# MLP up-projection: the seven-product weight group moves from activation chunks 12–15 to chunks 8–11, with quad order, engine schedules and waits reworked

A Trainium2 kernel in raw Bass, reviewed for correctness before it was run.

## The reference

~~~python
import math
import jax, jax.numpy as jnp
from jax import lax
import numpy as np
D_MODEL = 2048
BATCH = 1
SEQ = 256
DEPTH = 2
N_A = DEPTH // 2
N_B = DEPTH - N_A
DA_HEADS = 8
DA_HEAD_DIM = 128
DA_ROT = DA_HEAD_DIM // 4
DA_QKV = 3 * DA_HEADS * 2 * DA_HEAD_DIM
MLA_HEADS = 16
Q_LORA = 384
KV_LORA = 512
QK_NOPE = 128
QK_ROPE = 64
V_DIM = 128
D_FF = 4 * D_MODEL
ROPE_THETA = 500000.0
Q_BLOCK = 128
NORM_EPS = 1e-6
SUBLN_EPS = 1e-5
kernel_name = "yoco_diffattn_mla_hybrid"
def rms_norm(x, g, eps=NORM_EPS):
    xf = x.astype(jnp.float32)
    y = xf * lax.rsqrt(jnp.mean(xf * xf, axis=-1, keepdims=True) + eps)
    return (y * g.astype(jnp.float32)).astype(x.dtype)
def rope_cos_sin(positions, rot_dim, dtype):
    inv = ROPE_THETA ** (-jnp.arange(0, rot_dim, 2, dtype=jnp.float32) / rot_dim)
    ang = positions.astype(jnp.float32)[..., None] * inv
    return jnp.cos(ang).astype(dtype), jnp.sin(ang).astype(dtype)
def apply_rope(x, cos, sin):
    x1, x2 = jnp.split(x, 2, axis=-1)
    return jnp.concatenate([x1 * cos - x2 * sin, x2 * cos + x1 * sin], axis=-1)
def partial_rope(x, cos, sin, rot):
    return jnp.concatenate([apply_rope(x[..., :rot], cos, sin), x[..., rot:]], axis=-1)
def to_blocks(t):
    B, S = t.shape[:2]
    return jnp.moveaxis(t.reshape((B, S // Q_BLOCK, Q_BLOCK) + t.shape[2:]), 1, 0)
def from_blocks(t):
    t = jnp.moveaxis(t, 0, 1)
    return t.reshape((t.shape[0], t.shape[1] * t.shape[2]) + t.shape[3:])
def causal_softmax(s, blk_idx, seq):
    q_pos = blk_idx * Q_BLOCK + jnp.arange(Q_BLOCK)
    mask = jnp.arange(seq)[None, :] <= q_pos[:, None]
    return jax.nn.softmax(jnp.where(mask, s, -jnp.inf), axis=-1)
def diff_attention_core(q1, q2, k1, k2, v, lam):
    S = q1.shape[1]
    scale = DA_HEAD_DIM ** -0.5
    def block(args):
        qa, qb, i = args
        s1 = jnp.einsum('bqhd,bkhd->bhqk', qa, k1, preferred_element_type=jnp.float32) * scale
        s2 = jnp.einsum('bqhd,bkhd->bhqk', qb, k2, preferred_element_type=jnp.float32) * scale
        a = causal_softmax(s1, i, S) - lam * causal_softmax(s2, i, S)
        return jnp.einsum('bhqk,bkhe->bqhe', a.astype(v.dtype), v)
    out = lax.map(block, (to_blocks(q1), to_blocks(q2), jnp.arange(S // Q_BLOCK)))
    return from_blocks(out)
def diff_attention(h, w_qkv, lam_vecs, subln_g, w_o, cos, sin, layer_idx):
    B, S, _ = h.shape
    n_qk = DA_HEADS * 2 * DA_HEAD_DIM
    q, k, v = jnp.split(h @ w_qkv, [n_qk, 2 * n_qk], axis=-1)
    c, s_ = cos[:, :, None, :], sin[:, :, None, :]
    q = partial_rope(q.reshape(B, S, 2 * DA_HEADS, DA_HEAD_DIM), c, s_, DA_ROT)
    k = partial_rope(k.reshape(B, S, 2 * DA_HEADS, DA_HEAD_DIM), c, s_, DA_ROT)
    q = q.reshape(B, S, DA_HEADS, 2, DA_HEAD_DIM)
    k = k.reshape(B, S, DA_HEADS, 2, DA_HEAD_DIM)
    v = v.reshape(B, S, DA_HEADS, 2 * DA_HEAD_DIM)
    lam_init = 0.8 - 0.6 * math.exp(-0.3 * layer_idx)
    lv = lam_vecs.astype(jnp.float32)
    lam = jnp.exp(jnp.sum(lv[0] * lv[1])) - jnp.exp(jnp.sum(lv[2] * lv[3])) + lam_init
    o = diff_attention_core(q[..., 0, :], q[..., 1, :], k[..., 0, :], k[..., 1, :], v, lam)
    o = rms_norm(o, subln_g, eps=SUBLN_EPS) * (1.0 - lam_init)
    return o.reshape(B, S, DA_HEADS * 2 * DA_HEAD_DIM) @ w_o
def shared_latent_kv(x, kv_in_norm_g, w_dkv, kv_norm_g, w_ukv, cos, sin):
    B, S, _ = x.shape
    kv_a = rms_norm(x, kv_in_norm_g) @ w_dkv
    c_kv = rms_norm(kv_a[..., :KV_LORA], kv_norm_g)
    k_rope = apply_rope(kv_a[..., KV_LORA:], cos, sin)
    kv = (c_kv @ w_ukv).reshape(B, S, MLA_HEADS, QK_NOPE + V_DIM)
    return kv[..., :QK_NOPE], k_rope, kv[..., QK_NOPE:]
def mla_core(q_nope, q_rope, k_nope, k_rope, v):
    S = q_nope.shape[1]
    scale = (QK_NOPE + QK_ROPE) ** -0.5
    def block(args):
        qn, qr, i = args
        s = (jnp.einsum('bqhd,bkhd->bhqk', qn, k_nope, preferred_element_type=jnp.float32)
             + jnp.einsum('bqhr,bkr->bhqk', qr, k_rope, preferred_element_type=jnp.float32)) * scale
        p = causal_softmax(s, i, S)
        return jnp.einsum('bhqk,bkhd->bqhd', p.astype(v.dtype), v)
    out = lax.map(block, (to_blocks(q_nope), to_blocks(q_rope), jnp.arange(S // Q_BLOCK)))
    return from_blocks(out)
def mla_attention(h, w_dq, q_norm_g, w_uq, w_o, k_nope, k_rope, v, cos, sin):
    B, S, _ = h.shape
    cq = rms_norm(h @ w_dq, q_norm_g)
    q = (cq @ w_uq).reshape(B, S, MLA_HEADS, QK_NOPE + QK_ROPE)
    q_rope = apply_rope(q[..., QK_NOPE:], cos[:, :, None, :], sin[:, :, None, :])
    o = mla_core(q[..., :QK_NOPE], q_rope, k_nope, k_rope, v)
    return o.reshape(B, S, MLA_HEADS * V_DIM) @ w_o
def sq_relu_mlp(h, w_up, w_down):
    return jnp.square(jax.nn.relu(h @ w_up)) @ w_down
def setup_inputs(seed: int = 0) -> dict:
    key = jax.random.key(seed)
    ks = jax.random.split(key, 24)
    f32 = jnp.float32
    def w(k, shape, fan_in):
        return jax.random.normal(k, shape, f32) * (fan_in ** -0.5)
    def gain(k, shape):
        return 1.0 + 0.02 * jax.random.normal(k, shape, f32)
    return {
        "x": jax.random.normal(ks[0], (BATCH, SEQ, D_MODEL), f32),
        "positions": jnp.broadcast_to(jnp.arange(SEQ, dtype=jnp.int32), (BATCH, SEQ)),
        "a_norm_g": gain(ks[1], (N_A, D_MODEL)),
        "a_w_qkv": w(ks[2], (N_A, D_MODEL, DA_QKV), D_MODEL),
        "a_lambda": 0.1 * jax.random.normal(ks[3], (N_A, 4, DA_HEAD_DIM), f32),
        "a_subln_g": gain(ks[4], (N_A, 2 * DA_HEAD_DIM)),
        "a_w_o": w(ks[5], (N_A, DA_HEADS * 2 * DA_HEAD_DIM, D_MODEL), DA_HEADS * 2 * DA_HEAD_DIM),
        "kv_in_norm_g": gain(ks[6], (D_MODEL,)),
        "w_dkv": w(ks[7], (D_MODEL, KV_LORA + QK_ROPE), D_MODEL),
        "kv_norm_g": gain(ks[8], (KV_LORA,)),
        "w_ukv": w(ks[9], (KV_LORA, MLA_HEADS * (QK_NOPE + V_DIM)), KV_LORA),
        "b_norm_g": gain(ks[10], (N_B, D_MODEL)),
        "b_w_dq": w(ks[11], (N_B, D_MODEL, Q_LORA), D_MODEL),
        "b_q_norm_g": gain(ks[12], (N_B, Q_LORA)),
        "b_w_uq": w(ks[13], (N_B, Q_LORA, MLA_HEADS * (QK_NOPE + QK_ROPE)), Q_LORA),
        "b_w_o": w(ks[14], (N_B, MLA_HEADS * V_DIM, D_MODEL), MLA_HEADS * V_DIM),
        "mlp_norm_g": gain(ks[15], (DEPTH, D_MODEL)),
        "w_up": w(ks[16], (DEPTH, D_MODEL, D_FF), D_MODEL),
        "w_down": w(ks[17], (DEPTH, D_FF, D_MODEL), D_FF),
        "final_norm_g": gain(ks[18], (D_MODEL,)),
    }
def reference(x, positions, a_norm_g, a_w_qkv, a_lambda, a_subln_g, a_w_o,
              kv_in_norm_g, w_dkv, kv_norm_g, w_ukv,
              b_norm_g, b_w_dq, b_q_norm_g, b_w_uq, b_w_o,
              mlp_norm_g, w_up, w_down, final_norm_g):
    cos_a, sin_a = rope_cos_sin(positions, DA_ROT, x.dtype)
    cos_b, sin_b = rope_cos_sin(positions, QK_ROPE, x.dtype)
    k_nope = k_rope = v = None
    for l in range(DEPTH):
        if l < N_A:
            x = x + diff_attention(rms_norm(x, a_norm_g[l]), a_w_qkv[l], a_lambda[l],
                                   a_subln_g[l], a_w_o[l], cos_a, sin_a, l)
        else:
            j = l - N_A
            if j == 0:
                k_nope, k_rope, v = shared_latent_kv(x, kv_in_norm_g, w_dkv, kv_norm_g,
                                                     w_ukv, cos_b, sin_b)
            x = x + mla_attention(rms_norm(x, b_norm_g[j]), b_w_dq[j], b_q_norm_g[j],
                                  b_w_uq[j], b_w_o[j], k_nope, k_rope, v, cos_b, sin_b)
        x = x + sq_relu_mlp(rms_norm(x, mlp_norm_g[l]), w_up[l], w_down[l])
    return rms_norm(x, final_norm_g)
_drawn_inputs = setup_inputs
def setup_inputs(seed=0):
    import zlib
    import numpy as np
    out = dict(_drawn_inputs(seed))
    spreads = {}
    factors = {'a_subln_g': 4.101,
     'kv_in_norm_g': 8.0,
     'kv_norm_g': 8.0,
     'b_norm_g': 8.0,
     'b_q_norm_g': 8.0,
     'mlp_norm_g': 2.714,
     'final_norm_g': 2.868}
    for name, (base, spread) in spreads.items():
        noise = np.random.default_rng([zlib.crc32(name.encode()), seed]).standard_normal(out[name].shape)
        drawn = base * np.exp(spread * noise) if base else spread * noise
        out[name] = __import__('jax').numpy.asarray(drawn.astype(out[name].dtype))
    for name, factor in factors.items():
        out[name] = (out[name] * factor).astype(out[name].dtype)
    return out
~~~

## The kernel before

This version passed the check below.

Parts that the change does not touch are left out, as marked.

~~~python
from contextlib import ExitStack
import concourse.bass as bass
import numpy as np
from concourse import mybir
F32 = mybir.dt.float32
F32R = mybir.dt.float32r
I32 = mybir.dt.int32
ALU = mybir.AluOpType
ACT = mybir.ActivationFunctionType
AX = mybir.AxisListType
P = 128
SEQ, D = 256, 2048
TT = SEQ // P
KC = D // P
NB = 512
DFF = 4 * D
DA_HEADS, DA_DIM, DA_ROT = 8, 128, 32
MLA_HEADS, Q_LORA, KV_LORA, NOPE, ROPE, VDIM = 16, 384, 512, 128, 64, 128
THETA = 500000.0
EPS, SUB_EPS = 1e-6, 1e-5
LAM_INIT = 0.2
DA_SCALE = float(DA_DIM) ** -0.5
MLA_SCALE = float(NOPE + ROPE) ** -0.5
MASKED = -3.0e38
KEYS = P + 2 * P
DA_PAIRS = DA_HEADS // 2
QUARTERS = DFF // D
JB = D // NB
MLA_PAIRS = MLA_HEADS // 2
MLA_GROUPS = MLA_HEADS // 4
MLA_CHUNKS = (4, 3, 3, 4)
B_QKV = 0
B_WO = B_QKV + 3 * DA_PAIRS
B_MLP = [B_WO + JB, 0]
B_DKV = B_MLP[0] + 2 * JB * QUARTERS
B_RQ = B_DKV + 1
B_MLA = B_RQ + 1
B_BWO = B_MLA + MLA_GROUPS
B_MLP[1] = B_BWO + JB
B_END = B_MLP[1] + 2 * JB * QUARTERS
U_UP, U_QUARTER = JB // 2, JB
U_WO = (2 * DA_PAIRS, DA_PAIRS)
U_MLP = [(U_WO[0] + 2, U_WO[1] + 2), None]
U_DKV = (U_MLP[0][0] + U_QUARTER * QUARTERS, U_MLP[0][1] + U_QUARTER * QUARTERS)
U_MLA = (U_DKV[0] + 1, U_DKV[1] + 1)
U_BWO = (U_MLA[0] + 2 * MLA_GROUPS, U_MLA[1] + 2 * MLA_GROUPS)
U_MLP[1] = (U_BWO[0] + 2, U_BWO[1] + 2)
FIRST = 8
G_A, G_MLP, G_KVIN, G_B, G_KV, G_Q, G_SUB, G_END, G_PAD = 0, (16, 32), 48, 64, 80, 84, 87, 89, 96
FORMS = ("B22", "T1", "B21", "B11", "T2", "T3", "T4")
IN_EXTRA = ("T1", "B11", "T3")
SHARED = ("T1", "B11", "T2", "T3")
IN_RING = ("B22", "B21", "T2", "T4")
DOWN_FIRST = ((0, 0), (0, 1), (1, 0), (1, 1))
DOWN_LAST = ((0, 3), (1, 3))
SUMS = {"T1": 1, "T3": 2, "T2": 3, "T4": 4}
# ... lines 57 to 61 left out
GROUP = {key: n for n, key in enumerate(groups_of(0) + groups_of(1))}
SHARE = {key: n for n, key in enumerate(key for key in GROUP if key[0] != "down" or key[3] == 0)}
UP_PAIR = {key: n for n, key in enumerate(key for key in GROUP if key[0] == "up")}
DOWN_SHARE = {key: n for n, key in enumerate(key for key in SHARE if key[0] in ("first", "down") and key[2] < QUARTERS - 1)}
FORM_SETS = 3 + 2 * (QUARTERS - 1)
# ... lines 67 to 69 left out
TWO_PI = 2 * np.pi
# ... lines 71 to 78 left out
def rope_frequencies():
    a = np.float32(THETA) ** (-np.arange(0, DA_ROT, 2, dtype=np.float32) / np.float32(DA_ROT))
    b = np.float32(THETA) ** (-np.arange(0, ROPE, 2, dtype=np.float32) / np.float32(ROPE))
    return np.tile(np.concatenate([a, b]).astype(np.float32)[None], (P, 1))
# ... lines 83 to 90 left out
def trunk(nc, x, positions, a_w_qkv, a_lambda, a_w_o, w_dkv, w_ukv, b_w_dq, b_w_uq, b_w_o, w_up, w_down,
# ... lines 92 to 94 left out
    W_QKV, W_O, W_BO = chunked(a_w_qkv[0]), chunked(a_w_o[0]), chunked(b_w_o[0])
    W_UP = [chunked(w_up[l]) for l in range(2)]
    W_DOWN = [chunked(w_down[l]) for l in range(2)]
    W_DKV, W_DQ, W_UKV, W_UQ = chunked(w_dkv), chunked(b_w_dq[0]), chunked(w_ukv), chunked(b_w_uq[0])
    x_tok = x[0].rearrange("(t p) n -> p t n", p=P)
    out_tok = out[0].rearrange("(t p) n -> p t n", p=P)
    with ExitStack() as ctx:
        def sb(name, shape, dt=F32):
            return ctx.enter_context(nc.sbuf_tensor(name, shape, dt))
        def psum(name, shape):
            return ctx.enter_context(nc.psum_tensor(name, shape, F32))
        def sem(name):
            return ctx.enter_context(nc.semaphore(name))
# ... lines 108 to 307 left out
        def _(sp):
# ... lines 309 to 356 left out
            def out_proj(b0, w, v0):
                with sp.Fori(0, 2) as j:
                    whole(b0 + j, w, NB * j)
                for i, (j, r) in enumerate(((2, 0), (2, 1), (2, 2), (3, 2), (2, 3), (3, 0), (3, 1), (3, 3))):
                    quad(b0 + 2 + i // 4, i % 4, w[:, 4 * r:4 * r + 4, NB * j:NB * j + NB], later=int(i == 6))
                    if i in (1, 4):
                        move_chunk(v0 + i // 4)
            out_proj(B_WO, W_O, V_WO)
            def mlp(l, v_in):
                def move_quads(q, j):
# ... lines 367 to 370 left out
                    if j == JB - 1:
                        sp.wait_ge(form_step, 4 * (FORM_SETS * l + 2 * q + 2) + 4)
                    for a in range(4):
                        sp.dma_start(quads_moved[:, :, a, :], quads[32 * a:32 * a + 32, :]).then_inc(sq_moves, 16)
                def first_down(q):
                    b = B_MLP[l] + 2 * JB * q + JB
                    for k, (j, r) in enumerate(DOWN_FIRST + ((0, 2), (1, 2)) + DOWN_LAST):
                        src = W_DOWN[l][:, KC * q + 4 * r:KC * q + 4 * r + 4, NB * j:NB * j + NB]
                        quad(b + k // 4, k % 4, src)
                        if k in (3, 5):
                            move_quads(q, JB - 2 + k // 4)
                def pair(q):
                    b = B_MLP[l] + 2 * JB * q + JB + 2
                    order = ((2, 0), (2, 1), (2, 2), (3, 2), (3, 0), (2, 3), (3, 3), (3, 1))
                    for i, (j, r) in enumerate(order):
                        src = W_DOWN[l][:, KC * q + 4 * r:KC * q + 4 * r + 4, NB * j:NB * j + NB]
                        quad(b + i // 4, i % 4, src, later=int(i in (0, 6)))
                def up_pair(q, i, after_pair=False):
                    b = B_MLP[l] + 2 * JB * q + 2 * i
                    order = ((0, 0), (0, 1), (0, 2), (0, 3), (1, 3), (1, 0), (1, 1), (1, 2))
                    for k, (j, r) in enumerate(order):
                        col = D * q + NB * (2 * i + j)
                        src = W_UP[l][:, 4 * r:4 * r + 4, col:col + NB]
                        quad(b + k // 4, k % 4, src, later=int(k == 7 or after_pair and k == 1))
                        if i and k in (3, 5):
                            move_quads(q, k // 4)
                for k, (j, r) in enumerate(((0, 0), (0, 1), (0, 2), (1, 0), (1, 1), (0, 3), (1, 3), (1, 2))):
                    quad(B_MLP[l] + k // 4, k % 4, W_UP[l][:, 4 * r:4 * r + 4, NB * j:NB * j + NB])
                    if k in (2, 4):
                        move_chunk(v_in + JB - 2 + k // 4)
                up_pair(0, 1, after_pair=True)
                for q in range(QUARTERS - 1):
                    first_down(q)
                    pair(q)
                    up_pair(q + 1, 0, after_pair=True)
                    up_pair(q + 1, 1)
                q = QUARTERS - 1
                first_down(q)
                for j in range(2, JB):
                    for r in range(4):
                        src = W_DOWN[l][:, KC * q + 4 * r:KC * q + 4 * r + 4, NB * j:NB * j + NB]
                        quad(B_MLP[l] + 2 * JB * q + JB + j, r, src, later=int(j == 2 and r == 0))
                        if l == 0 and j == 3 and r in (1, 3):
                            move_chunk(V_MLP0 + r // 2)
            mlp(0, V_WO)
# ... lines 416 to 419 left out
            W_K, W_V = (W_UKV.rearrange("p c (h a n) -> p c h a n", a=2, n=P)[:, :, :, a, :] for a in range(2))
            W_UQH = W_UQ.rearrange("p c (h n) -> p c h n", n=NOPE + ROPE)
# ... lines 422 to 487 left out
        def _(pe):
            mm, tr = nc.tensor.matmul, nc.tensor.transpose
            def wait_bank(s, uses, bank):
                if not (isinstance(uses, int) and uses == 0):
                    pe.wait_ge(drained[s], 2 * uses - 1 + bank)
            def half_tok(b, hf, s, op, n=NB, chunks=2, first=False, last=False, uses=0, by_tile=False, within=None,
                         starts=(True, True)):
                pe.wait_ge(lo_ready, 8 * b + hf + 1)
# ... lines 496 to 499 left out
                for c, t in order:
# ... lines 501 to 509 left out
                    if within and (c, t) == order[2]:
                        within()
                done.then_inc(pe_halves, 1)
            def two_halves(b, hf, s, op, first=False, last=False, uses=0):
                for t in range(TT):
                    for h in range(2):
                        pe.wait_ge(lo_ready, 8 * b + hf + h + 1)
                        for c in range(2):
# ... lines 518 to 526 left out
                            if end and t == 0:
                                done.then_inc(bank0_done, 1)
                done.then_inc(pe_halves, 2)
            def chunks_of(buf, c0, n=2):
                return [[buf[:, c0 + c, i, :] for i in range(2)] for c in range(n)]
            def block_tok(b, s, uses, buf, n=NB, ready=None, aside=None, urgent=False, within=None):
                for hf in range(8):
                    if ready:
# ... lines 535 to 553 left out
            def first_chunks():
                for c in range(FIRST):
# ... lines 556 to 572 left out
                    if c % 2:
                        done.then_inc(pe_halves, 1)
            def transpose_qk(i, b0):
                pe.wait_ge(roped, i + 1)
# ... lines 577 to 645 left out
            last = DA_PAIRS - 1
            block_tok(B_WO, 1, U_WO[1], opB, ready=lambda hf: pe.wait_ge(opB_lo, 2 * hf + 2), aside={
                2: lambda: transpose_attn(2 * last, 2, 4 * last + 4),
                4: lambda: transpose_o(last)}, within={3: lambda: da_values(last, 4 * last + 4)})
            def seven(group, b, hf0, buf, c0, made, uses, opens, closes):
                act11, act12 = ([[buf[:, c0 + 2 * k + c, i, 0:P] for i in range(2)] for c in range(2)]
                                for k in range(2))
# ... lines 653 to 657 left out
                for f in FORMS:
# ... lines 659 to 670 left out
                    for c in range(2):
# ... lines 672 to 675 left out
                        done = mm(o, a_lo, hi[:, place + c, :], start=False, stop=last and c == 1)
                    done.then_inc(pe_extra if f in IN_EXTRA else pe_halves, 1)
            def shares_free(share):
                if share:
                    pe.wait_ge(shared_copied, 4 * share)
            def out_proj(l, b0, uses):
# ... lines 682 to 685 left out
                shares_free(SHARE["out", l])
                pe.wait_ge(form_lo, FORM_SETS * l + 1)
                seven(GROUP["out", l], b, 4, opB, 8, [forms[0][:, i] for i in range(2)], uses[0] + 1, True, SHARED)
                for hf in range(2):
# ... lines 690 to 714 left out
            def mlp(l, v_in):
                u = U_MLP[l]
                def pair(q, uses):
                    b = B_MLP[l] + 2 * JB * q + JB + 2
                    for hf in range(4):
                        half_tok(b, hf, 1, chunks_of(opB, 2 * hf), first=hf == 0, uses=uses[1])
                    shares_free(SHARE["down", l, q, 0])
                    seven(GROUP["down", l, q, 0], b, 4, opB, 8, [forms[0][:, i] for i in range(2)], uses[0], True, ())
                    for hf in range(2):
                        half_tok(b + 1, hf, 0, chunks_of(opB, 2 * hf), first=hf == 0, uses=uses[0], starts=(False, True))
                    pe.wait_ge(form_lo, FORM_SETS * l + 2 * q + 4)
                    seven(GROUP["down", l, q, 1], b + 1, 2, opB, 12, [forms[1][:, i] for i in range(2)], None, False, SHARED + ("B21", "T4"))
                    for hf in (6, 7):
                        half_tok(b + 1, hf, 0, chunks_of(opB, 2 * hf - 8), last=hf == 7)
                def up_pair(q, i):
                    b = B_MLP[l] + 2 * JB * q + 2 * i
                    uses = [u[k] + U_QUARTER * q + i for k in range(2)]
                    for hf in range(6):
                        half_tok(b, hf, 1, chunks_of(opA, 2 * hf), first=hf == 0, uses=uses[1])
                    shares_free(SHARE["up", l, q, i])
                    pe.wait_ge(form_lo, FORM_SETS * l + 2)
                    seven(GROUP["up", l, q, i], b, 6, opA, 12, x_forms, uses[0], True, SHARED + ("B21", "T4"))
                    for hf in range(6):
                        half_tok(b + 1, hf + 2, 0, chunks_of(opA, 2 * hf), first=hf == 0, last=hf == 5, uses=uses[0],
                                 starts=(False, True))
                def up_first():
                    b, ready = B_MLP[l], opA_ready(v_in)
                    for hf in range(6):
                        ready(hf)
                        half_tok(b, hf, 1, chunks_of(opA, 2 * hf), first=hf == 0, uses=u[1])
                    for hf in range(4):
                        half_tok(b + (hf + 6) // 8, (hf + 6) % 8, 0, chunks_of(opA, 2 * hf), first=hf == 0, uses=u[0])
                    ready(6)
                    ready(7)
                    shares_free(SHARE["up", l, 0, 0])
                    pe.wait_ge(form_lo, FORM_SETS * l + 2)
                    seven(GROUP["up", l, 0, 0], b + 1, 2, opA, 12, x_forms, None, True, SHARED + ("B21", "T4"))
                    for hf in (6, 7):
                        half_tok(b + 1, hf, 0, chunks_of(opA, 2 * hf - 4), last=hf == 7)
                up_first()
                up_pair(0, 1)
                def first_down(q):
                    b, n = B_MLP[l] + 2 * JB * q + JB, 2 * JB * (QUARTERS * l + q)
                    def plain_quad(k, j, r):
                        for h in range(2):
                            if j == 0:
                                pe.wait_ge(hid_lo, n + 2 * r + h + 1)
                            half_tok(b, 2 * k + h, 1 - j, chunks_of(opB, 4 * r + 2 * h), first=r == 0 and h == 0,
                                     last=r == 3 and h == 1, uses=u[1 - j] + U_QUARTER * q + U_UP)
                    for k, (j, r) in enumerate(DOWN_FIRST):
                        plain_quad(k, j, r)
                    pe.wait_ge(hid_lo, n + 6)
                    shares_free(SHARE["first", l, q])
                    pe.wait_ge(form_lo, FORM_SETS * l + 2 * q + 3)
                    seven(GROUP["first", l, q], b + 1, 0, opB, 8, [forms[0][:, i] for i in range(2)], None, True, SHARED)
                    for k, (j, r) in enumerate(DOWN_LAST):
                        plain_quad(6 + k, j, r)
                for q in range(QUARTERS - 1):
# ... lines 773 to 808 left out
            def half_heads(b, hf, s, op, first, last, uses):
# ... lines 810 to 813 left out
                for c, (c_hi, c_lo) in enumerate(op):
                    for h in range(4):
# ... lines 816 to 819 left out
                        done = mm(o, w_lo, c_hi, start=False, stop=last and c == len(op) - 1 and h % 2 == 1,
                                  skip_group_check=True)
                done.then_inc(pe_halves, 1)
            def transpose_qr(g):
                pe.wait_ge(roped, 2 * DA_PAIRS + 2 + g)
# ... lines 825 to 916 left out
        def _(act):
            fn = nc.scalar.activation
            def split(b, hf, kind=None, slot=None):
# ... lines 920 to 929 left out
                if not isinstance(b, int) or 8 * b + hf >= 4:
                    act.wait_ge(pe_halves, 8 * b + hf - 3)
                if kind in ("dkv", "rq"):
                    for c in range(2):
# ... lines 934 to 951 left out
            def used(b):
                act.wait_ge(pe_halves, 8 * b + 8)
            def x_squares(v, s, uses):
                j = v % JB
# ... lines 956 to 960 left out
            def x_move(v):
                act.wait_ge(x_turns, v - JB + 1)
                act.wait_ge(xT_lo, 4 * v)
                for a in range(4):
                    act.dma_start(quads_moved[:, :, a, :], quads[32 * a:32 * a + 32, :]).then_inc(x_moves, 16)
            def x_hi(v, gain):
                act.wait_ge(x_moves, 64 * (v - JB) + 64)
                c = JB * (v % JB)
# ... lines 969 to 1142 left out
            def copy_shared():
                for k in range(4):
                    fn(down_shared[k], side[k], ACT.Copy).then_inc(shared_copied, 1)
            def seven(group, b, hf0, own, other, between):
                (o, o_loads), (t, t_loads) = own, other
                source = {"B11": raw[:, o, 0:2, :], "B21": raw[:, o, 2:4, :], "B22": raw[:, t, 2:4, :],
                          "T1": w_sum, "T2": raw[:, t, 2:4, :], "T3": raw[:, t, 0:2, :], "T4": w_sum}
                for f in FORMS:
# ... lines 1151 to 1162 left out
                    else:
                        hf = hf0 + IN_RING.index(f)
                        act.wait_ge(pe_halves, 8 * b + hf - 3)
                        fn(whi[:, 2 * (hf % 4):2 * (hf % 4) + 2, :], source[f], ACT.Copy).then_inc(hi_ready, 1)
                    if f in between:
# ... lines 1168 to 1190 left out
            def mlp(l, v_in, v_out, nxt, squares_from):
# ... lines 1192 to 1200 left out
                def square_first(q, i):
                    act.wait_ge(drained[1], 2 * (u[1] + U_QUARTER * q + i) + 2)
                    fn(squares, turn_order(up_sq.rearrange("p t n -> p (t n)")), ACT.Relu).then_inc(relu_done, 2)
                    act.wait_ge(relu_done, 4 * UP_PAIR["up", l, q, i] + 2)
                    square()
                def square_second(q, i):
                    for t in range(TT):
                        act.wait_ge(drained[0], 2 * (u[0] + U_QUARTER * q + i) + t + 1)
                        fn(squares[:, 4 * t:4 * t + 4], turn_order(up_shared[2 * t + 1]), ACT.Relu).then_inc(relu_done, 1)
                    act.wait_ge(relu_done, 4 * UP_PAIR["up", l, q, i] + 4)
                    square()
                def down_forms(q, g):
# ... lines 1213 to 1251 left out
                def up_pair(q, i, after):
                    b = B_MLP[l] + 2 * JB * q + 2 * i
                    split(b, 3)
                    if after == "up":
                        square_second(q, i - 1)
                    split(b, 4)
                    if after == "up":
                        hid_high(q, 2 * i - 2)
                    split(b, 5)
                    between = {"T4": lambda: hid_high(q, 2 * i - 1)}
                    if after == "down":
                        between = {"B22": lambda: scale_shared(("down", l, q - 1, 0))}
                    seven(GROUP["up", l, q, i], b, 6, (3, b), (0, b + 1), between)
                    for hf in range(2, 6):
                        split(b + 1, hf)
                    act.wait_ge(pe_halves, 8 * b + 10)
                    if after == "down":
                        act.wait_ge(shared_added, 32 * DOWN_SHARE["down", l, q - 1, 0] + 32)
                    for k in range(4):
                        fn(up_shared[k], side[k], ACT.Copy).then_inc(shared_copied, 1)
                    split(b + 1, 6)
                    split(b + 1, 7)
                    square_first(q, i)
                    split(b + 2, 0)
                    split(b + 2, 1)
                    split(b + 2, 2)
                def last_gains():
                    act.wait_ge(hid_lo, 2 * JB * 2 * QUARTERS)
                    act.dma_start(g_high, final_norm_g[D // 2:D].partition_broadcast(P)).then_inc(g_high_in, 16)
                def up_first():
                    b = B_MLP[l]
                    for hf in range(3, 8):
                        split(b, hf)
                    x_hi(v_in + JB - 1, G_MLP[l])
                    split(b + 1, 0)
                    form_high(x_forms[0], FORM_SETS * l + 1)
                    split(b + 1, 1)
                    seven(GROUP["up", l, 0, 0], b + 1, 2, (1, b + 1), (2, b + 1), {})
                    split(b + 1, 6)
                    split(b + 1, 7)
                    split(b + 2, 0)
                    act.wait_ge(pe_halves, 8 * b + 14)
                    for k in range(4):
                        fn(up_shared[k], side[k], ACT.Copy).then_inc(shared_copied, 1)
                    split(b + 2, 1)
                    square_first(0, 0)
                    split(b + 2, 2)
                up_first()
                up_pair(0, 1, "up")
                for q in range(QUARTERS - 1):
                    first_down(q)
                    pair(q)
                    up_pair(q + 1, 0, "down")
                    up_pair(q + 1, 1, "up")
                q = QUARTERS - 1
                first_down(q)
                def chunk_squares(j):
                    s = (j + 1) % 2
                    act.wait_ge(last_added, 2 * l + 2)
                    x_squares(squares_from + j, s, u[s] + U_QUARTER * q + U_UP + j // 2 + 1)
                def first_squares():
                    chunk_squares(0)
                    chunk_squares(1)
                for j in range(2, JB):
                    b, s = B_MLP[l] + 2 * JB * q + JB + j, (j + 1) % 2
                    asides = {}
                    if v_out is not None and j == 2:
                        asides = {8: lambda: x_hi(v_out, None)}
                    elif v_out is not None:
                        asides = {3: lambda: chunk_squares(0), 4: lambda: x_hi(v_out + 1, None),
                                  5: lambda: x_move(v_out + 2), 6: lambda: chunk_squares(1), 7: lambda: chunk_squares(2),
                                  8: lambda: x_hi(v_out + 2, None)}
                    elif j == 2:
                        asides = {5: last_gains, 8: first_squares}
# ... lines 1326 to 1371 left out
            def mla_keys(g):
                if g:
                    act.wait_ge(scores_done, 4 * DA_PAIRS + 4 * g)
                act.wait_ge(pe_halves, 8 * (B_MLA + g) + 2)
                keys = acc[1][:].rearrange("p b (h t) -> p (b h) t", h=2)
                fn(k_hi, keys, ACT.Copy).then_inc(k_ready, 1)
                fn(k_first[:], keys[:, :, 0:P], ACT.Copy).then_inc(k_ready, 1)
            def mla_queries(g):
                act.wait_ge(pe_halves, 8 * (B_MLA + g) + 4)
                queries = acc[0][:].rearrange("p b (h t) -> p (b h) t", h=2)
                fn(q_hi, queries[:, :, P:SEQ], ACT.Copy).then_inc(q_ready, 1)
                fn(q_first[:], queries[:, :, 0:P], ACT.Copy).then_inc(q_ready, 1)
            def mla_v(g):
                act.wait_ge(pe_halves, 8 * (B_MLA + g) + 8)
                fn(v_mla, acc[0][:], ACT.Copy).then_inc(drained[0], 2)
            def mla_qr(g):
# ... lines 1388 to 1462 left out
        def _(dve):
# ... lines 1464 to 1490 left out
            def used(b):
                dve.wait_ge(pe_halves, 8 * b + 8)
            def turn(dest, src, tokens):
                for a in tokens:
# ... lines 1495 to 1500 left out
            def x_turn(v, s, added):
# ... lines 1502 to 1509 left out
                done.then_inc(x_turns, 1)
            def x_lo(v, gain):
                c = JB * (v % JB)
                high, low = (opA[:, c:c + 4, i, :].rearrange("p f (a n) -> p f a n", n=32) for i in range(2))
# ... lines 1514 to 1517 left out
                for k in range(4):
                    dve.wait_ge(xT_hi, 4 * v + k + 1)
                    stt(out=low[:, k], in0=sqT[:, k], scalar=gains[:, gain + c + k:gain + c + k + 1],
                        in1=high[:, k].bitcast(F32), op0=ALU.mult, op1=ALU.subtract).then_inc(xT_lo, 1)
            def stream_stats(t, squared):
                dve.wait_ge(xsq, 2 * JB * (t + 1))
                nc.vector.tensor_reduce(xms[:, t, :], xss[:, t, :, :], AX.X, ALU.add).then_inc(xstat, 1)
# ... lines 1525 to 1571 left out
            def x_first_chunk(c):
                dve.wait_ge(xT_hi, c + 1)
                stt(out=opA[:, c, 1, :], in0=xT[:, c, :] if c else x0, scalar=gains[:, G_A + c:G_A + c + 1],
                    in1=opA[:, c, 0, :].bitcast(F32), op0=ALU.mult, op1=ALU.subtract).then_inc(xT_lo, 1)
            def x_first(i):
                x_first_chunk(2 * i)
# ... lines 1578 to 1590 left out
            def first_stats():
                dve.wait_ge(xstat, 1)
                ts_(xms2[:, 0, :], side[3][:, 0:TT], 1.0 / D, EPS, ALU.mult, ALU.add).then_inc(xstat, 1)
            def first_split(c, ready, done):
                dve.wait_ge(ready, c // 2 + 1)
                tt_(wlo[:, c, :], raw[:, c // 4, c % 4, :], whi[:, c, :].bitcast(F32), ALU.subtract).then_inc(done, 1)
            nc.vector.memset(junk[:, 0, 0:P], 0.0).then_inc(zeros_ready, 1)
# ... lines 1598 to 1796 left out
            def form_sums(whole, nth):
# ... lines 1798 to 1806 left out
                tt_(f3, a12, f6, ALU.subtract).then_inc(form_step, 1)
            def form_low(made, nth):
                dve.wait_ge(form_hi, nth + 1)
                tt_(made[1], form_raw, made[0].bitcast(F32), ALU.subtract).then_inc(form_lo, 1)
            def low(f, group, b, hf0, src):
# ... lines 1812 to 1817 left out
                else:
# ... lines 1819 to 1821 left out
                    tt_(wlo[:, places, :], src, whi[:, places, :].bitcast(F32), ALU.subtract).then_inc(lo_ready, 1)
            def seven(group, b, hf0, own, other, lows_before, after):
                (o, o_loads), (t, t_loads) = own, other
                n, e = 4 * group, 3 * group
# ... lines 1826 to 1858 left out
            def out_proj(l, b0, uses, v0, gain):
# ... lines 1860 to 1880 left out
                split(b + 1, 4)
                dve.wait_ge(pe_halves, 8 * b + 10)
                add_product(None, 1, uses[1] + 1, slice(2 * NB, 3 * NB))
                split(b + 1, 5)
# ... lines 1885 to 1899 left out
            def mlp(l, v_in, v_out, nxt):
# ... lines 1901 to 1913 left out
                def sum_first(q, i):
                    dve.wait_ge(shared_sums, 4 * SHARE["up", l, q, i] + 3)
                    if l or q or i:
                        dve.wait_ge(sq_moves, 64 * (JB * (QUARTERS * l + q) + 2 * i))
# ... lines 1918 to 1920 left out
                def sum_second(q, i):
                    used(B_MLP[l] + 2 * JB * q + 2 * i + 1)
                    dve.wait_ge(shared_sums, 4 * SHARE["up", l, q, i] + 4)
                    for t in range(TT):
                        part = up_shared[2 * t + 1]
                        tt_(part, acc[0][:, t, :], part, ALU.add).then_inc(drained[0], 1)
                def with_norm_weight(j):
                    dve.wait_ge(*((g_out_in, 16) if j < 2 else (g_high_in, 16)))
                    for t in range(TT):
                        dve.wait_ge(xsq, 2 * (V_MLP1 + j) + t + 1)
                        y = xs[:, t, NB * j:NB * j + NB]
                        tt_(y, y, g_columns(j), ALU.mult).then_inc(xg_ready, 1)
                def add_scaled(b, s, prior, cols):
                    if b is not None:
                        used(b)
                    dve.wait_ge(drained[s], prior)
                    dve.wait_ge(rs_ready, 2 * l + 2)
                    for t in range(TT):
                        stt(out=xs[:, t, cols], in0=acc[s][:, t, :], scalar=rs[:, 2 * l + 1, t:t + 1],
                            in1=xs[:, t, cols], op0=ALU.mult, op1=ALU.add).then_inc(drained[s], 1)
                def down_set(q, nth):
                    return FORM_SETS * l + 2 * q + nth + 2
                def x_form_sums():
                    tt_(act_whole, opA[:, 12:16, 0, :].bitcast(F32), opA[:, 12:16, 1, :].bitcast(F32),
                        ALU.add).then_inc(act_rebuilt, 1)
                    dve.wait_ge(act_rebuilt, 2 * l + 2)
                    form_sums(act_whole.rearrange("p f (a n) -> p f a n", n=32), FORM_SETS * l + 1)
                def first_down(q):
                    b, key = B_MLP[l] + 2 * JB * q + JB, ("first", l, q)
                    uses = [u[s] + U_QUARTER * q + U_UP for s in range(2)]
                    split(b, 3)
                    up_turn(q, JB - 1)
                    split(b, 4)
                    hid_low(q, JB - 2)
                    form_sums(sqT, down_set(q, 0))
                    split(b, 5)
                    def after_first():
                        split(b, 6)
                        form_low(down_form(0), down_set(q, 0))
                    seven(GROUP[key], b + 1, 0, (0, b + 1), (1, b + 1), 8 * b + 3,
                          {"first sum": after_first, "second sum": lambda: split(b, 7), "B11": lambda: hid_low(q, JB - 1)})
                    split(b + 1, 4)
                    if q < QUARTERS - 1:
# ... lines 1964 to 1966 left out
                    if q < QUARTERS - 1:
                        form_low(down_form(1), down_set(q, 1))
                    split(b + 1, 7)
                    split(b + 2, 0)
                    if q:
                        dve.wait_ge(shared_added, 32 * DOWN_SHARE["first", l, q - 1] + 32)
                    dve.wait_ge(pe_halves, 8 * b + 14)
                    add_scaled(None, 1, 2 * uses[1], slice(0, NB))
                    split(b + 2, 1)
# ... lines 1976 to 1979 left out
                def pair(q):
# ... lines 1981 to 1989 left out
                    if q:
                        dve.wait_ge(shared_added, 32 * DOWN_SHARE["down", l, q - 1, 0] + 32)
                    dve.wait_ge(pe_halves, 8 * b + 14)
                    add_scaled(None, 1, 2 * uses[1], slice(2 * NB, 3 * NB))
                    for hf in range(3):
                        split(b + 2, hf)
                    add_scaled(b + 1, 0, 2 * uses[0], slice(3 * NB, 4 * NB))
                def last_share_added():
                    key = ("first", l, QUARTERS - 1)
                    dve.wait_ge(shared_sums, 4 * SHARE[key] + 4)
                    for s in range(2):
                        dve.wait_ge(drained[s], 2 * (u[s] + U_QUARTER * (QUARTERS - 1) + U_UP + 1))
                    for t, both in enumerate((junk[:].rearrange("p a n -> p (a n)"), o_sb[:].rearrange("p a t n -> p (a t n)"))):
                        stt(out=xs[:, t, 0:2 * NB], in0=both, scalar=rs[:, 2 * l + 1, t:t + 1],
                            in1=xs[:, t, 0:2 * NB], op0=ALU.mult, op1=ALU.add).then_inc(last_added, 1)
                def up_pair(q, i, follows):
                    b = B_MLP[l] + 2 * JB * q + 2 * i
                    if follows == "up":
                        sum_second(q, i - 1)
                    split(b, 3)
                    def after_first():
                        up_turn(q, 2 * i - 1)
                        split(b, 4)
                        if follows == "up":
                            hid_low(q, 2 * i - 2)
                    after = {"first sum": after_first, "second sum": lambda: split(b, 5), "T4": lambda: hid_low(q, 2 * i - 1)}
                    if follows == "down":
                        combine(SHARE["down", l, q - 1, 0], down_shared)
                        split(b, 4)
                        after = {"first sum": lambda: split(b, 5)}
                    seven(GROUP["up", l, q, i], b, 6, (3, b), (0, b + 1), 8 * b + 3, after)
                    for hf in range(2, 6):
                        split(b + 1, hf)
                    combine(SHARE["up", l, q, i], up_shared)
                    split(b + 1, 6)
                    sum_first(q, i)
                    split(b + 1, 7)
                    up_turn(q, 2 * i)
                    for hf in range(3):
                        split(b + 2, hf)
                def up_first():
                    b = B_MLP[l]
                    for hf in range(3, 8):
                        split(b, hf)
                    x_lo(v_in + JB - 1, G_MLP[l])
                    stream_stats(2 * l + 1, True)
                    x_form_sums()
                    split(b + 1, 0)
                    form_low(x_forms, FORM_SETS * l + 1)
                    seven(GROUP["up", l, 0, 0], b + 1, 2, (1, b + 1), (2, b + 1), 8 * b + 8,
                          {"first sum": lambda: split(b + 1, 1)})
                    split(b + 1, 6)
                    combine(SHARE["up", l, 0, 0], up_shared)
                    sum_first(0, 0)
                    split(b + 1, 7)
                    split(b + 2, 0)
                    split(b + 2, 1)
                    up_turn(0, 0)
                    split(b + 2, 2)
                up_first()
                up_pair(0, 1, "up")
                for q in range(QUARTERS - 1):
                    sum_second(q, 1)
                    first_down(q)
                    pair(q)
                    up_pair(q + 1, 0, "down")
                    up_pair(q + 1, 1, "up")
                q = QUARTERS - 1
                sum_second(q, 1)
                first_down(q)
                def turned(j):
                    s = (j + 1) % 2
                    dve.wait_ge(last_added, 2 * l + 2)
                    x_turn(v_out + j, s, 2 * (u[s] + U_QUARTER * q + U_UP + j // 2 + 1))
# ... lines 2064 to 2067 left out
                def second_turned():
                    x_lo(v_out, None)
                    turned(1)
                def third_turned():
                    turned(2)
                    x_lo(v_out + 1, None)
                def weighted():
                    with_norm_weight(0)
# ... lines 2076 to 2124 left out
            def mla_rope(g):
                dve.wait_ge(pe_halves, 8 * (B_MLA + g) + 6)
                dve.wait_ge(roped, 2 * DA_PAIRS + 1 + g)
                view = acc[1][:, :, 0:4 * ROPE].rearrange("p t (h w) -> p t h w", h=4)
# ... lines 2129 to 2248 left out
_INS = ["x", "positions", "a_w_qkv", "a_lambda", "a_w_o", "w_dkv", "w_ukv", "b_w_dq", "b_w_uq", "b_w_o", "w_up",
        "w_down", "final_norm_g"]
def kernel(**inputs):
# ... lines 2252 to 2256 left out
    for name in _INS + list(laid_out):
        a = np.ascontiguousarray(laid_out[name] if name in laid_out else inputs[name])
        arrays[f"in_{name}"] = a
        args.append(nc.dram_tensor(f"in_{name}", a.shape, mybir.dt.from_np(a.dtype), kind="ExternalInput").ap())
    arrays["in_freqs"] = rope_frequencies()
    args.append(nc.dram_tensor("in_freqs", (P, 48), F32, kind="ExternalInput").ap())
    args.append(nc.dram_tensor("out_0", (1, SEQ, D), F32, kind="ExternalOutput").ap())
# ... lines 2264 to 2267 left out
~~~

## The change

The seven-product group of each up-projection pair now covers opA chunks 8–11, so its sums and split forms can be built before the last chunk of x has been turned and moved. The first up pair takes the shape that `first_down` already has: quads of two output columns in `DOWN_FIRST` order, then the group in block b+1 slots 0 and 1, then the r = 3 quads. The last chunk's `x_hi`, `x_lo` and statistics move behind form B11, off the critical path at the start of the MLP. Later pairs load r = 3 ahead of r = 2 in the first output column to match.

~~~diff
--- before.py
+++ after.py
@@ -386,16 +386,16 @@
                         src = W_DOWN[l][:, KC * q + 4 * r:KC * q + 4 * r + 4, NB * j:NB * j + NB]
                         quad(b + i // 4, i % 4, src, later=int(i in (0, 6)))
                 def up_pair(q, i, after_pair=False):
                     b = B_MLP[l] + 2 * JB * q + 2 * i
-                    order = ((0, 0), (0, 1), (0, 2), (0, 3), (1, 3), (1, 0), (1, 1), (1, 2))
+                    order = ((0, 0), (0, 1), (0, 3), (0, 2), (1, 2), (1, 0), (1, 1), (1, 3))
                     for k, (j, r) in enumerate(order):
                         col = D * q + NB * (2 * i + j)
                         src = W_UP[l][:, 4 * r:4 * r + 4, col:col + NB]
                         quad(b + k // 4, k % 4, src, later=int(k == 7 or after_pair and k == 1))
                         if i and k in (3, 5):
                             move_quads(q, k // 4)
-                for k, (j, r) in enumerate(((0, 0), (0, 1), (0, 2), (1, 0), (1, 1), (0, 3), (1, 3), (1, 2))):
+                for k, (j, r) in enumerate(DOWN_FIRST + ((0, 2), (1, 2)) + DOWN_LAST):
                     quad(B_MLP[l] + k // 4, k % 4, W_UP[l][:, 4 * r:4 * r + 4, NB * j:NB * j + NB])
                     if k in (2, 4):
                         move_chunk(v_in + JB - 2 + k // 4)
                 up_pair(0, 1, after_pair=True)
@@ -729,29 +729,32 @@
                 def up_pair(q, i):
                     b = B_MLP[l] + 2 * JB * q + 2 * i
                     uses = [u[k] + U_QUARTER * q + i for k in range(2)]
                     for hf in range(6):
-                        half_tok(b, hf, 1, chunks_of(opA, 2 * hf), first=hf == 0, uses=uses[1])
+                        half_tok(b, hf, 1, chunks_of(opA, 2 * hf if hf < 4 else 2 * hf + 4), first=hf == 0, uses=uses[1])
                     shares_free(SHARE["up", l, q, i])
                     pe.wait_ge(form_lo, FORM_SETS * l + 2)
-                    seven(GROUP["up", l, q, i], b, 6, opA, 12, x_forms, uses[0], True, SHARED + ("B21", "T4"))
+                    seven(GROUP["up", l, q, i], b, 6, opA, 8, x_forms, uses[0], True, SHARED + ("B21", "T4"))
                     for hf in range(6):
-                        half_tok(b + 1, hf + 2, 0, chunks_of(opA, 2 * hf), first=hf == 0, last=hf == 5, uses=uses[0],
+                        half_tok(b + 1, hf + 2, 0, chunks_of(opA, 2 * hf if hf < 4 else 2 * hf + 4), first=hf == 0, last=hf == 5, uses=uses[0],
                                  starts=(False, True))
                 def up_first():
                     b, ready = B_MLP[l], opA_ready(v_in)
-                    for hf in range(6):
+                    for hf in range(4):
                         ready(hf)
                         half_tok(b, hf, 1, chunks_of(opA, 2 * hf), first=hf == 0, uses=u[1])
                     for hf in range(4):
-                        half_tok(b + (hf + 6) // 8, (hf + 6) % 8, 0, chunks_of(opA, 2 * hf), first=hf == 0, uses=u[0])
-                    ready(6)
-                    ready(7)
+                        half_tok(b, hf + 4, 0, chunks_of(opA, 2 * hf), first=hf == 0, uses=u[0])
+                    ready(4)
+                    ready(5)
                     shares_free(SHARE["up", l, 0, 0])
                     pe.wait_ge(form_lo, FORM_SETS * l + 2)
-                    seven(GROUP["up", l, 0, 0], b + 1, 2, opA, 12, x_forms, None, True, SHARED + ("B21", "T4"))
+                    seven(GROUP["up", l, 0, 0], b + 1, 0, opA, 8, x_forms, None, True, SHARED)
                     for hf in (6, 7):
-                        half_tok(b + 1, hf, 0, chunks_of(opA, 2 * hf - 4), last=hf == 7)
+                        ready(hf)
+                        half_tok(b + 1, hf - 2, 1, chunks_of(opA, 2 * hf), last=hf == 7)
+                    for hf in (6, 7):
+                        half_tok(b + 1, hf, 0, chunks_of(opA, 2 * hf), last=hf == 7)
                 up_first()
                 up_pair(0, 1)
                 def first_down(q):
                     b, n = B_MLP[l] + 2 * JB * q + JB, 2 * JB * (QUARTERS * l + q)
@@ -1279,21 +1282,20 @@
                     act.wait_ge(hid_lo, 2 * JB * 2 * QUARTERS)
                     act.dma_start(g_high, final_norm_g[D // 2:D].partition_broadcast(P)).then_inc(g_high_in, 16)
                 def up_first():
                     b = B_MLP[l]
-                    for hf in range(3, 8):
+                    for hf in range(3, 6):
                         split(b, hf)
-                    x_hi(v_in + JB - 1, G_MLP[l])
-                    split(b + 1, 0)
                     form_high(x_forms[0], FORM_SETS * l + 1)
-                    split(b + 1, 1)
-                    seven(GROUP["up", l, 0, 0], b + 1, 2, (1, b + 1), (2, b + 1), {})
-                    split(b + 1, 6)
-                    split(b + 1, 7)
-                    split(b + 2, 0)
-                    act.wait_ge(pe_halves, 8 * b + 14)
+                    split(b, 6)
+                    split(b, 7)
+                    seven(GROUP["up", l, 0, 0], b + 1, 0, (0, b + 1), (1, b + 1), {"B11": lambda: x_hi(v_in + JB - 1, G_MLP[l])})
+                    for hf in range(4, 8):
+                        split(b + 1, hf)
+                    act.wait_ge(pe_halves, 8 * b + 12)
                     for k in range(4):
                         fn(up_shared[k], side[k], ACT.Copy).then_inc(shared_copied, 1)
+                    split(b + 2, 0)
                     split(b + 2, 1)
                     square_first(0, 0)
                     split(b + 2, 2)
                 up_first()
@@ -1940,9 +1942,9 @@
                             in1=xs[:, t, cols], op0=ALU.mult, op1=ALU.add).then_inc(drained[s], 1)
                 def down_set(q, nth):
                     return FORM_SETS * l + 2 * q + nth + 2
                 def x_form_sums():
-                    tt_(act_whole, opA[:, 12:16, 0, :].bitcast(F32), opA[:, 12:16, 1, :].bitcast(F32),
+                    tt_(act_whole, opA[:, 8:12, 0, :].bitcast(F32), opA[:, 8:12, 1, :].bitcast(F32),
                         ALU.add).then_inc(act_rebuilt, 1)
                     dve.wait_ge(act_rebuilt, 2 * l + 2)
                     form_sums(act_whole.rearrange("p f (a n) -> p f a n", n=32), FORM_SETS * l + 1)
                 def first_down(q):
@@ -2028,22 +2030,26 @@
                     for hf in range(3):
                         split(b + 2, hf)
                 def up_first():
                     b = B_MLP[l]
-                    for hf in range(3, 8):
-                        split(b, hf)
-                    x_lo(v_in + JB - 1, G_MLP[l])
-                    stream_stats(2 * l + 1, True)
+                    split(b, 3)
                     x_form_sums()
-                    split(b + 1, 0)
-                    form_low(x_forms, FORM_SETS * l + 1)
-                    seven(GROUP["up", l, 0, 0], b + 1, 2, (1, b + 1), (2, b + 1), 8 * b + 8,
-                          {"first sum": lambda: split(b + 1, 1)})
-                    split(b + 1, 6)
+                    split(b, 4)
+                    split(b, 5)
+                    def after_first():
+                        split(b, 6)
+                        form_low(x_forms, FORM_SETS * l + 1)
+                    def last_chunk():
+                        x_lo(v_in + JB - 1, G_MLP[l])
+                        stream_stats(2 * l + 1, True)
+                    seven(GROUP["up", l, 0, 0], b + 1, 0, (0, b + 1), (1, b + 1), 8 * b + 6,
+                          {"first sum": after_first, "second sum": lambda: split(b, 7), "B11": last_chunk})
+                    for hf in range(4, 8):
+                        split(b + 1, hf)
                     combine(SHARE["up", l, 0, 0], up_shared)
+                    split(b + 2, 0)
+                    dve.wait_ge(pe_halves, 8 * b + 14)
                     sum_first(0, 0)
-                    split(b + 1, 7)
-                    split(b + 2, 0)
                     split(b + 2, 1)
                     up_turn(0, 0)
                     split(b + 2, 2)
                 up_first()
~~~

## The check

The check is the build for the chip, then a run in the instruction-level simulator with its race detector on. The run must end, and the outputs must be finite and agree with the reference within bounds. The ways it can end:

A. it passes
B. a data race: two accesses to the same memory (SBUF, PSUM or DRAM) that nothing orders, a PSUM bank conflict among them
C. a semaphore race: a wait that different increments can meet, or an increment or clear that is not ordered with a wait and can change what the wait sees
D. deadlock or hang: instructions wait on each other for ever, whether the build finds the cycle, the simulator stops, or the run times out
E. NaN or inf turns up in an output or on the way
F. wrong values: finite, but they differ from the reference by more than the check allows
G. a read of memory that was never written or still holds another tile's data, or an access out of bounds
H. the build refuses the kernel: no space, an operand or instruction that the hardware rules do not allow, or a check of the builder such as low-precision accumulation
I. the chip stops the program with an error

## The review, before the run

**Layout.** In `up_first`, SP now fills block b with (0,0),(0,1),(1,0),(1,1) and block b+1 with (0,2),(1,2),(0,3),(1,3).
- PE reads b halves 0–3 into acc[1] and halves 4–7 into acc[0], both with chunks 0–7.
- The group is at b+1 halves 0–3 with `opA, 8`. Then halves 4–5 go to acc[1] and 6–7 to acc[0], both with chunks 12–15. This matches.
- `up_pair` loads r = 0,1,3,2, then 2,0,1,3. `2 * hf if hf < 4 else 2 * hf + 4` gives 0,2,4,6,12,14. This matches, and `x_form_sums` reads chunks 8:12.

**PSUM groups.** Both accumulators are opened by plain halves. `closes` drops to `SHARED`, and `last=hf == 7` closes each accumulator afterwards, as in `first_down`. Safe.

**Drain counts.**
- T4 is b+1 half 3, so the side banks are complete at pe_halves 8b+12, which is what ACT waits for.
- acc[1] ends at b+1 half 5, count 8b+14. DVE waits for exactly that before `sum_first`. Safe.

**Progress.**
- ACT's `form_high` needs DVE's `x_form_sums`, which needs only `split(b, 3)` first.
- DVE's `form_low` follows `split(b, 6)`, and ACT issues both counterparts before its `seven`.
- `x_lo` at B11 needs `x_hi` at ACT's B11, whose move SP issues after quad k = 4.
- PE's `ready(6)` comes after the group.
- `lows_before` of 8b+6 equals the splits already issued.
- No cycle found.

**Raw weight slots (least trust).** `quad(b, k, ..., later=)` overwrites raw slot k of the previous block. Its body is not shown, but the call sites fix what `later` means. It is set exactly where the slot last held the group's own quad:
- `out_proj` i == 6, own slot 2.
- `pair` i == 0, own slot 0 of `first_down`.
- `pair` i == 6, own slot 2.
- `up_pair` k == 7, own slot 3.
- `after_pair and k == 1`, own slot 1 of `pair`'s second group.
- The last quarter's j == 2, r == 0, own slot 0.

The reason can be read from ACT's `seven`. Ring forms are B22, B21, T2, T4, and only these count in lo_ready. B11 is in `IN_EXTRA`, and its source is `raw[:, o, 0:2, :]`, the own slot. The ordinary release of slot 0 is both halves' lows, lo_ready 8(b+1)+2, which here means B22 and B21. B11 comes after B21 in `FORMS`. The extra count waits for T2's low, which is behind B11.

Before the change, own was `(1, b + 1)`, so `up_pair(0, 1, after_pair=True)` correctly delayed k == 1. Now own is `(0, b + 1)` and other is `(1, b + 1)`, but that call is unchanged. The delay stays on slot 1, where it is no longer needed: 8b+13 instead of 8b+12. Slot 0 gets none.

SP's `quad(b + 2, 0, ...)` can therefore pass at 8b+10 and start writing raw slot 0. ACT's B11 copy and DVE's B11 low may still have to read `raw[:, 0, 0:2, :]`, and a late sum may still need `raw[:, 0, 2:4, :]`.

Nothing earlier on SP closes this. The preceding quads wait for at most about 8b+8, and `move_chunk` concerns x. The hazard is a DMA write against engine reads with no order between them.

**Second suspicion.** `x_form_sums` reads `opA[:, 8:12, 1, :]`, written by DVE's own `x_lo(v_in + 2)`. Previously `stream_stats` stood between `x_lo` and the sums. Now only `split(b, 3)` visibly does, and its wait is for hi_ready, not xT_lo. The Trainium skill's VectorE page says program order alone does not protect a same-engine read after write. An unshown self-wait in the `out_proj` tail, such as `x_turn`'s, may cover it.

**Numerics.** The group only moves to other K chunks, so the error should be similar.

Chances: A 0.10, B 0.75, C 0.02, D 0.05, E 0.01, F 0.04, G 0.02, H 0.01, I 0.00

Forecast: B

## The result

The version failed with a data race.

~~~text
RaceCondition: Single-core race (core 0)
READ(opA) without proper synchronization with prior op WRITE(opA) which is DVE instruction #556, but this READ is only synchronized with DVE instructions through #555.
Prior Instruction I-15622 : DVE TensorScalarPtr wait:S[xT_hi]>=25 out=[dt.float32r@opA_set+4352:[[8192, 128], [1, 256]]] in=[dt.float32@prob_set:[[1536, 128], [128, 8], [1, 32]], dt.float32@gains_x0_set+24:[[352, 128], [1, 1]], dt.float32@opA_set+4096:[[8192, 128], [1, 256]]] op0=AluOpType.mult reverse0=False op1=AluOpType.subtract reverse1=False apply_transpose=False is_tensor_scalar_addr=False is_scalar_tensor_tensor=True is_tensor_tensor_scan=False negate_second_output=False  update:S[xT_lo]++1
Current Instruction I-15635 : DVE TensorTensor out=[dt.float32@attn_both_set:[[1536, 128], [1, 1024]]] in=[dt.float32@opA_set+4096:[[8192, 128], [512, 4], [1, 256]], dt.float32@opA_set+4352:[[8192, 128], [512, 4], [1, 256]]] op=AluOpType.add  update:S[act_rebuilt]++1
Prior Instruction Traceback:
  File 
~~~

## The repair

A later version passed the same check. Against the failing version:

~~~diff
--- before.py
+++ after.py
@@ -379,36 +379,36 @@
                         quad(b + k // 4, k % 4, src)
                         if k in (3, 5):
                             move_quads(q, JB - 2 + k // 4)
                 def pair(q):
                     b = B_MLP[l] + 2 * JB * q + JB + 2
                     order = ((2, 0), (2, 1), (2, 2), (3, 2), (3, 0), (2, 3), (3, 3), (3, 1))
                     for i, (j, r) in enumerate(order):
                         src = W_DOWN[l][:, KC * q + 4 * r:KC * q + 4 * r + 4, NB * j:NB * j + NB]
                         quad(b + i // 4, i % 4, src, later=int(i in (0, 6)))
-                def up_pair(q, i, after_pair=False):
+                def up_pair(q, i, behind=None):
                     b = B_MLP[l] + 2 * JB * q + 2 * i
                     order = ((0, 0), (0, 1), (0, 3), (0, 2), (1, 2), (1, 0), (1, 1), (1, 3))
                     for k, (j, r) in enumerate(order):
                         col = D * q + NB * (2 * i + j)
                         src = W_UP[l][:, 4 * r:4 * r + 4, col:col + NB]
-                        quad(b + k // 4, k % 4, src, later=int(k == 7 or after_pair and k == 1))
+                        quad(b + k // 4, k % 4, src, later=int(k in (7, behind)))
                         if i and k in (3, 5):
                             move_quads(q, k // 4)
                 for k, (j, r) in enumerate(DOWN_FIRST + ((0, 2), (1, 2)) + DOWN_LAST):
                     quad(B_MLP[l] + k // 4, k % 4, W_UP[l][:, 4 * r:4 * r + 4, NB * j:NB * j + NB])
                     if k in (2, 4):
                         move_chunk(v_in + JB - 2 + k // 4)
-                up_pair(0, 1, after_pair=True)
+                up_pair(0, 1, behind=0)
                 for q in range(QUARTERS - 1):
                     first_down(q)
                     pair(q)
-                    up_pair(q + 1, 0, after_pair=True)
+                    up_pair(q + 1, 0, behind=1)
                     up_pair(q + 1, 1)
                 q = QUARTERS - 1
                 first_down(q)
                 for j in range(2, JB):
                     for r in range(4):
                         src = W_DOWN[l][:, KC * q + 4 * r:KC * q + 4 * r + 4, NB * j:NB * j + NB]
                         quad(B_MLP[l] + 2 * JB * q + JB + j, r, src, later=int(j == 2 and r == 0))
                         if l == 0 and j == 3 and r in (1, 3):
                             move_chunk(V_MLP0 + r // 2)
@@ -1937,18 +1937,19 @@
                         used(b)
                     dve.wait_ge(drained[s], prior)
                     dve.wait_ge(rs_ready, 2 * l + 2)
                     for t in range(TT):
                         stt(out=xs[:, t, cols], in0=acc[s][:, t, :], scalar=rs[:, 2 * l + 1, t:t + 1],
                             in1=xs[:, t, cols], op0=ALU.mult, op1=ALU.add).then_inc(drained[s], 1)
                 def down_set(q, nth):
                     return FORM_SETS * l + 2 * q + nth + 2
                 def x_form_sums():
+                    dve.wait_ge(xT_lo, 4 * (v_in + JB - 1))
                     tt_(act_whole, opA[:, 8:12, 0, :].bitcast(F32), opA[:, 8:12, 1, :].bitcast(F32),
                         ALU.add).then_inc(act_rebuilt, 1)
                     dve.wait_ge(act_rebuilt, 2 * l + 2)
                     form_sums(act_whole.rearrange("p f (a n) -> p f a n", n=32), FORM_SETS * l + 1)
                 def first_down(q):
                     b, key = B_MLP[l] + 2 * JB * q + JB, ("first", l, q)
                     uses = [u[s] + U_QUARTER * q + U_UP for s in range(2)]
                     split(b, 3)
                     up_turn(q, JB - 1)
~~~

## Which parts matter

Each of these was run through the same check:

- only the part of the repair at lines 1946 to 1946 (from `tt_(act_whole, opA[:, 8:12, 0, :].bitcast(F32), opA[:, 8:12, 1, :].bit`) of the failing version: failed with a data race ("RaceCondition: Single-core race (core 0) / WRITE(raw) without proper synchronization with prior op READ(raw) which is DVE instruction #580, but this WRITE is only synchronized with DVE instructions through #578. The current op is SDMA packets on HWDGE queue of SP (qSPDynamicHW) engines 0,1,2,3,4,5,6,7,8,9,10,11,12,13,14,15 (#112 on engine 0). / Prior Instruction I-15673 : DVE TensorTensor wait:S[extra_hi_ready]>=5 out=[dt.float32r@extra_lo_set:[[2048, 128], [1, 1024]]] in=[dt.float32@raw_set:[[8192, 128], [1, 1024]], dt.float32@extra_hi_set:[[2048, 128],")
- the repair without its part at lines 1946 to 1946 (from `tt_(act_whole, opA[:, 8:12, 0, :].bitcast(F32), opA[:, 8:12, 1, :].bit`) of the failing version: failed with a data race, as before

## Why

The change contains two independent races. The tool stops at the first; a run of part of the repair shows the second.

**The reported race, on opA.** The new `x_form_sums` reads `opA[:, 8:12, 0, :]` and `opA[:, 8:12, 1, :]`. The row of opA is 8192 elements, 512 per chunk, so offset 4352 is 8·512 + 256: chunk 8, low part.

The prior write waits for `xT_hi]>=25`. In `x_lo` that wait is `4 * v + k + 1`, so v = 6 and k = 0. This gives c = 4·(6 % 4) = 8, which agrees with the offset. The writer is therefore the first of the four low parts of chunk v_in + 2, with v_in = 4.

The reader, I-15635, reads offsets 4096 and 4352 over four chunks and prints no wait. Writer and reader are both DVE instructions. The checker does not accept DVE program order: the read is "only synchronized with DVE instructions through #555", and the write is #556.

In the old code `x_lo(v_in + JB - 1, G_MLP[l])` and `stream_stats(2 * l + 1, True)` preceded `x_form_sums()`. In the new code only `split(b, 3)` precedes it in `up_first`, so whatever ordered the old read is gone. It must have stood in `stream_stats`, the one call between the old `x_lo` and the old read, but which wait it was is not settled, because part of `stream_stats` is left out.

**The second race, on raw.** With only the xT_lo wait added, the run fails with WRITE(raw) by SP's DMA against a DVE read. That read takes 1024 elements from offset 0 of raw, that is `raw[:, 0, 0:2, :]`. This is B11's source now that `own` is `(0, b + 1)`. Its wait, `extra_hi_ready]>=5`, fits the second extra form of group 1 (3·1 + 2), assuming the left-out `groups_of` puts this group second.

The late release in `up_pair(0, 1, after_pair=True)` stayed at k == 1, where the old group had its own quad in slot 1. Slot 0 was refilled at the ordinary release, which reached DVE #578 while the read is #580.

**The repair.**
- `dve.wait_ge(xT_lo, 4 * (v_in + JB - 1))` is 4·7 = 28 for the failing trip, which is the count after the fourth low part of v = 6. The sum then starts only when all four have completed.
- `behind=0` with `later=int(k in (7, behind))` moves the late release to the quad that refills slot 0.

Both are true orderings, not ways to quiet the checker. The runs show that both are needed: the wait alone leaves the raw race, and the SP lines alone leave the failure "as before".

`up_pair(q + 1, 0, behind=1)` keeps the old behaviour under a new parameter and cures nothing.

The exact semaphore values inside `quad` are not shown.

## On a chip

For opA, harm is not shown: the Trainium skill's "VectorE: DVE Perf Modes" page measures stale same-engine reads with no semaphore, but says one intervening Vector instruction removes them, and between the last of the four low parts and the read stands at least `split(b, 3)`, whose body is left out. The raw race can do real harm, since a DMA may put the next weights into slot 0 while DVE is still forming B11's low part, giving wrong products whenever timing allows. That second point rests on the code and the partial run's message; neither was run on a chip.

## The review in hindsight

The forecast B is right, and both races were named. The order was not: the review put the raw slot first, while the tool stopped on what the review called the "Second suspicion".

The raw argument held, though the release counts it inferred for `quad` are not shown. It set each `later` flag against the slot of the group's own quad and saw that `own` had moved to slot 0 while the call had not. The partial run confirmed B11's low as an unprotected read.

The opA argument was left half open: "An unshown self-wait in the `out_proj` tail, such as `x_turn`'s, may cover it." Lines left out kept it from being closed. The visible code leaned towards a race, though: two lines further on, `x_form_sums` waits on its own `act_rebuilt` before reading what the same engine has just written, and nothing similar stood before the read of opA.

The progress section's "needs only `split(b, 3)` first" is about deadlock, and DVE's order supports it there. For its data the sum also needs the four low parts of chunk v_in + 2, which the second suspicion names.

## What to carry to other kernels

When a reader is moved earlier on the same engine, find which wait used to stand between it and its producer, and put an explicit completion wait in its place. Program order on the Vector engine is not enough for the race detector.

When a group of work moves to other ring slots, recheck every call that releases a slot late: the flag must follow the slot whose last reader comes late. After one race is found, keep looking, because the tool stops at the first.
